# A change to a kernel

A Trainium2 kernel in raw Bass. Each change is traced through the code before it is run; then its result is given, and at the end why.

## The inputs

From the reference program:

~~~python
D_MODEL = 1024
BATCH = 1
SEQ = 512
DEPTH = 1
DEC_BATCH = 1
DEC_SEQ = 64
PAST_LEN = 128
CHUNK = 64
H_M = 4
HD_M = 128
D_M = H_M * HD_M
CONV_W = 4
H_FOX = 8
HD_FOX = 64
D_FOX = H_FOX * HD_FOX
FOX_BLOCK = 128
H_MEM = 4
HD_MEM = 128
D_MEM = H_MEM * HD_MEM
N_MEM = 256
N_BRANCH = 3
SPLIT_SIZES = (D_M, D_M, D_M, D_M, H_M, H_M, D_FOX, D_FOX, D_FOX, H_FOX, D_MEM, N_BRANCH * D_MODEL)
N_IN = 4 * D_M + 2 * H_M + 3 * D_FOX + H_FOX + D_MEM + N_BRANCH * D_MODEL
PEER_HEADS = 8
PEER_DQ = 256
N_KEYS = 128
N_EXPERTS = N_KEYS * N_KEYS
PEER_TOPK = 16
PEER_BLOCK = 256
EPS = 1e-6
kernel_name = 'hybrid_mlstm_fox_peer_stream'
~~~

The reference program's inputs, by name, type and shape:

~~~text
x_prompt: float32 [1, 512, 1024]
x_sample: float32 [1, 64, 1024]
mem_prompt: float32 [1, 256, 1024]
cache_fox_k: float32 [1, 1, 128, 8, 64]
cache_fox_v: float32 [1, 1, 128, 8, 64]
cache_fox_lf: float32 [1, 1, 128, 8]
state_mlstm_c: float32 [1, 1, 4, 128, 128]
state_mlstm_n: float32 [1, 1, 4, 128]
state_mlstm_m: float32 [1, 1, 4]
state_conv: float32 [1, 1, 3, 1024]
cache_mem_k: float32 [1, 1, 256, 4, 128]
cache_mem_v: float32 [1, 1, 256, 4, 128]
norm_mix: float32 [1, 1024]
w_in: float32 [1, 1024, 7184]
conv_w: float32 [1, 4, 1024]
conv_b: float32 [1, 1024]
b_m_i: float32 [1, 4]
b_m_f: float32 [1, 4]
norm_m_head: float32 [1, 512]
b_fox_f: float32 [1, 8]
norm_mem: float32 [1, 1024]
w_mem_kv: float32 [1, 1024, 1024]
w_up_m: float32 [1, 512, 1024]
w_up_f: float32 [1, 512, 1024]
w_up_c: float32 [1, 512, 1024]
w_out: float32 [1, 1024, 1024]
norm_ffn: float32 [1, 1024]
peer_wq: float32 [1, 1024, 2048]
peer_keys: float32 [1, 8, 2, 128, 128]
peer_u: float32 [1, 16384, 1024]
peer_v: float32 [1, 16384, 1024]
norm_final: float32 [1024]
~~~

## The kernel

This version passes the check below. Parts that the changes do not touch are left out, as marked.

~~~python
from contextlib import ExitStack
import concourse.bass as bass
from concourse import mybir
F32 = mybir.dt.float32
BF16 = mybir.dt.bfloat16
U32 = mybir.dt.uint32
ALU = mybir.AluOpType
ACT = mybir.ActivationFunctionType
AX = mybir.AxisListType
P = 128
D = 1024
KT = D // P
TP, TS = 512, 64
T = TP + TS
# ... lines 15 to 19 left out
FD = 64
# ... lines 21 to 24 left out
TOPK = 16
NHC = NPH * 2
NCH = 128
GRP = 4
NG = NCH // GRP
# ... lines 30 to 44 left out
U_WQ2 = U_OUT2 + KT
U_PEER = U_WQ2 + NHC
N_TWICE = KT + NHC
U_V = U_PEER + NCH
RAW, RING = 4, 8
MQ, MK, FQ, FK, CQ, MO = 0, 4, 8, 12, 16, 20
FILL_SLOTS = [MO + k for k in range(4)] + [FQ + k for k in range(12)]
PRE_TILES = 4
FV_BANKS = {2: 0, 3: 1, 0: 4, 1: 5}
TURN_AT = 18
N_PARTS = 16
PIECE = 8
H_PIECES = (N_PROJ - PRE_TILES) * 6 // HM
WARM_UP = 13
LEAD = 6
AHEAD = 2
GATE_SLOTS = 8
N_MEM_ITEMS = HC * NTT
PAIR_STEPS = 6
KEYS = T + PAST
C_MIX, C_FFN, C_FIN, C_MEM, C_HEAD, C_CW, C_CB, C_ZB, C_IB = 0, 8, 16, 24, 32, 36, 68, 76, 77
N_PAR = 78
NSP = P
NST = TOPK * NPH
NX = P // 2
ND = NST + NX
# ... lines 71 to 77 stand in the diff
BODY = RING
J_G = 7
GT = 8
V_LAST = 4
Y_PIECES = ((0, 1), (1, 1), (2, 2), (4, 2), (6, 2))
FIN_ADDS = {4: (1,), 5: (2, 3), 6: (4, 5), 7: (6, 7)}
G_BODY = 6
TBLK = GT * G_BODY
NBLK = TD // TBLK
N_STEP = TD // GT
N_VLOW = 4
LAG = 2
J_END = J_G + NBLK
EXP_AT, TURN_TK = 7, 3
PIECES = 8
N_TK = 21
NCAND = 5 * TOPK
N_HB = 4
A_STEPS = 4 * (NHC // 2)
OUT_BANKS = (0, 1, 4, 5)
DVE_FIRST = 4
LOW_A = {3: U_WQ + 2, 5: U_WQ + 4, 7: U_WQ + 6}
NBK = 6
DOTS_WQ, DOTS_AT = 12, 4
FETCH_AT = U_WQ2 + RING - 1
# ... lines 103 to 107 left out
GG = 2 * GRP
LAST_ON = NCH - BODY
# ... lines 110 to 132 left out
def blocks_of(kind, qi):
    if kind == "fox" and qi == 4:
        return [(TS, P), (0, TS)]
    return [(b * P, P) for b in range(columns(kind, qi) // P)]
def own(hh):
    return slice(FD * hh, FD * hh + FD)
def pair_base(hp):
    return N_MEM_ITEMS + 2 * NTT * (hp - 1) if hp else 3
def norms_before(t):
    if t < PRE_TILES:
        return 0
    if t > N_PROJ:
        return HM
    h, first = (t - PRE_TILES) // 3, (t - PRE_TILES) % 3 == 0
    return max(h - 1, 0) if first else h
def fill_index(x):
    return x + 2 * norms_before(x // 2)
def norm_index(h):
    return 2 * (PRE_TILES + 3 * (h + 1) + 1 + h)
def gate_pieces(i):
    n, first, total = (HF + HC) * NTT, 6 * N_PROJ + LEAD, 6 * N_GATE - LEAD - AHEAD
    return range(first + (AHEAD if i else 0) + total * i // n, first + AHEAD + total * (i + 1) // n)
def gate_halves(i):
    return [p // 3 for p in gate_pieces(i) if p % 3 == 2]
# ... lines 157 to 162 stand in the diff
        return 0
    if d < NFT * DOTS_EARLY:
        return 5 + d * 40 // (NFT * DOTS_EARLY)
    if s - RG < DOTS_BEFORE:
        return 45 + (d - NFT * DOTS_EARLY) * 3 // 8
    if s - RG < dots_until(N_STEP):
        return J_G * BODY - 1 + (s - RG - DOTS_BEFORE) // DOTS_STEP * BODY // G_BODY
    return J_END * BODY - 1 + (s - RG - dots_until(N_STEP)) // 3
def acc_slot(j):
    return CQ + j % 4
def merged_count(j):
    return 4 * (j // 2) + 3 + j % 2
def program(nc, a, o):
    ctx = ExitStack()
    with ctx:
        BASE = (nc.sbuf_base + 63) // 64 * 64
        used = [BASE]
        def place(name, offset, shape, dt):
            return nc.alloc_sbuf_tensor_at(name, shape, dt, offset=offset)
        def sb(name, shape, dt):
            size = 2 if dt == BF16 else 4
            n = size
            for x in shape[1:]:
                n *= x
            t = place(name, used[0], shape, dt)
            used[0] += (n + 31) // 32 * 32
            return t
# ... lines 190 to 193 left out
        ACT_HI = used[0]
# ... lines 195 to 202 left out
        causal_at = used[0]
# ... lines 204 to 206 left out
        iota_at = used[0]
# ... lines 208 to 216 left out
        ARENA = used[0]
# ... lines 218 to 224 left out
        used[0] = ARENA + 24 * T * 4
        V0 = used[0]
        mv = sb("mv", [P, NTT, 512], F32)
        fv = sb("fv", [P, NTT, 512], F32)
        k_even = place("k_even", V0, [P, 2, 2, KEYS], BF16)
        q_even = place("q_even", V0 + 4 * KEYS * 2, [P, 2, 2, T], BF16)
        k_odd = place("k_odd", ARENA + CQ * T * 4, [P, 3, KEYS], BF16)
        q_odd = place("q_odd", ARENA + CQ * T * 4 + 3 * KEYS * 2, [P, 2, 2, T], BF16)
        mg_hi = place("mg_hi", V0, [P, KT, T], BF16)
        mg_lo = place("mg_lo", V0 + KT * T * 2, [P, KT, T], BF16)
        mem_hi = place("mem_hi", V0, [P, KT, NMEM], BF16)
        mem_lo = place("mem_lo", V0 + 4096, [P, KT, NMEM], BF16)
        raw_hi = place("raw_hi", V0 + 8192, [P, KT, T], BF16)
        raw_lo = place("raw_lo", V0 + 8192 + KT * T * 2, [P, KT, T], BF16)
# ... lines 239 to 244 left out
        W0 = used[0]
        wk = sb("wk", [P, 5, T], F32)
        R0 = used[0]
# ... lines 248 to 250 left out
        cum_at = used[0]
        cum = sb("cum", [P, 704], F32)
        c_row = sb("c_row", [4, T], F32)
        cum3 = place("cum3", used[0] - T * 4, [P, 704], BF16)
# ... lines 255 to 274 left out
        assert used[0] <= nc.sbuf_usable_end, used[0] - nc.sbuf_usable_end
        xg_hi = place("xg_hi", V0 + 2 * KT * T * 2, [P, KT, T], BF16)
        xg_lo = place("xg_lo", V0 + 3 * KT * T * 2, [P, KT, T], BF16)
        GSB = P * TBLK * 4
        used[0] = ACT_HI
        h_hi = sb("h_hi", [P, KT, TD], BF16)
        h_lo = sb("h_lo", [P, KT, TD], BF16)
        eqA = place("eqA", ACT_HI, [P, 2, TOPK, P], BF16)
        iota16A = place("iota16A", ACT_HI + 8192, [P, TOPK, P], BF16)
        assert ACT_HI + 8192 + 4096 <= used[0]
        tripA = sb("tripA", [P, 3, NA], F32)
        best = sb("best", [P, NPH, TOPK], F32)
        bi = sb("bi", [P, NPH, TOPK], U32)
        ab = sb("ab", [P, 2, NPH, TOPK], U32)
        topf3 = place("topf3", used[0], [P, 2, TOPK, LH], BF16)
        topf = sb("topf", [P, 2, TOPK, NPH], BF16)
        abf3 = place("abf3", used[0], [P, 2, TOPK, LH], BF16)
        abf = sb("abf", [P, 2, TOPK, NPH], BF16)
        gs = sb("gs", [P, 2, NFT * NPH + LH], F32)
        assert used[0] <= ACT_HI + 2 * KT * T * 2
        used[0] = ARENA
        sqA = sb("sqA", [P, KT, NA], F32)
        qrA = place("qrA", ARENA, [P, 2, NA], F32)
        used[0] = ARENA + 2 * NA * 4
        candA = sb("candA", [P, NPH, NCAND], F32)
        candB = sb("candB", [P, NPH, NCAND], F32)
        sqB = sb("sqB", [P, 3, TD], F32)
        hA = sb("hA", [P, KT, NA], F32)
        hB = sb("hB", [P, N_HB, TD], F32)
        S3 = sb("S3", [P, NHC // 2, NKEY], F32)
        rest = sb("rest", [P, NHC // 2, NKEY], F32)
        qrB = sb("qrB", [P, 2, TD], F32)
        rowA = sb("rowA", [P, NA], F32)
        rowB = sb("rowB", [P, TD], F32)
        top = sb("top", [P, NFT, NHC, TOPK], F32)
        topi = sb("topi", [P, NFT, NHC, TOPK], U32)
        top3 = sb("top3", [P, NHC // 2, TOPK], F32)
        topi3 = sb("topi3", [P, NHC // 2, TOPK], U32)
        keys = sb("keys", [P, NHC, NKEY], F32)
        assert used[0] <= V0
        gsb = place("gsb", ARENA, [P, 2, P, TBLK], F32)
        LATE = ARENA + 2 * GSB
        used[0] = LATE
        hb = sb("hb", [P, 2, TD], F32)
        FREED = used[0]
        tripB = sb("tripB", [P, 3, TD], F32)
# ... lines 321 to 333 stand in the diff
        x_rep = sb("x_rep", [P, D], F32)
        accX = place("accX", used[0] - D * 4, [P, D], F32)
        rowi = sb("rowi", [P, ND], U32)
        share = sb("share", [P, ND], F32)
        rowf = place("rowf", used[0], [P, ND], F32)
        wsp = sb("wsp", [P, ND], F32)
        sel = sb("sel", [P, NX], F32)
        dots = place("dots", causal_at, [P, ND], F32)
# ... lines 342 to 356 stand in the diff
        gd = nc.dram_tensor("gd", (NBK, P, NCH, TBLK), F32, kind="Internal").ap()
        hd = nc.dram_tensor("hd", (NG, P, GRP, TD), F32, kind="Internal").ap()
        gz = nc.dram_tensor("gz", (N_GATE, P, T), F32, kind="Internal").ap()
        raw_loaded = [sem(f"raw_loaded{i}") for i in range(RAW)]
        hi_ready, lo_ready, unit_used = sem("hi_ready"), sem("lo_ready"), sem("unit_used")
        mem_in, x_in, par_in, small_in, cw_in = sem("mem_in"), [sem(f"x_in{i}") for i in range(4)], sem("par_in"), sem("small_in"), sem("cw_in")
        keys_in = sem("keys_in")
        consts, filled = sem("consts"), sem("filled")
        n_sq, n_add, n_ssq, n_rms, n_inv = sem("n_sq"), sem("n_add"), sem("n_ssq"), sem("n_rms"), sem("n_inv")
        n_scaled, n_hi, n_lo = sem("n_scaled"), sem("n_hi"), sem("n_lo")
        t_evac, nat_evac, memk_evac = sem("t_evac"), sem("nat_evac"), sem("memk_evac")
        row_dve, row_act, c_turned, cS_ready = sem("row_dve"), sem("row_act"), sem("c_turned"), sem("cS_ready")
        tails_kept, mn_split = sem("tails_kept"), sem("mn_split")
        xs_ready, conv_step, conv_y, conv_done = sem("xs_ready"), sem("conv_step"), sem("conv_y"), sem("conv_done")
        early_out, late_out, conv_out, state_out = sem("early_out"), sem("late_out"), sem("conv_out"), sem("state_out")
        m_bn, m_bc, m_s, m_arg, m_exp, m_mask = sem("m_bn"), sem("m_bc"), sem("m_s"), sem("m_arg"), sem("m_exp"), sem("m_mask")
        m_sw, m_acc, m_act, m_dve, m_ssq = sem("m_sw"), sem("m_acc"), sem("m_act"), sem("m_dve"), sem("m_ssq")
        m_kt, m_st = sem("m_kt"), sem("m_st")
        nb_sq, nb_hi, nb_dve, mo_sig = sem("nb_sq"), sem("nb_hi"), sem("nb_dve"), sem("mo_sig")
        f_hi, f_lo, f_cum = sem("f_hi"), sem("f_lo"), sem("f_cum")
        cum_put, cum_kept, cum_zero, cum_split = sem("cum_put"), sem("cum_kept"), sem("cum_zero"), sem("cum_split")
        a_sc, a_max, a_neg, a_exp = sem("a_sc"), sem("a_max"), sem("a_neg"), sem("a_exp")
        a_rcp, a_norm, a_tr, a_pt = sem("a_rcp"), sem("a_norm"), sem("a_tr"), sem("a_pt")
        a_pv, a_oh, a_ol = sem("a_pv"), sem("a_oh"), sem("a_ol")
# ... lines 381 to 390 left out
        h_written = [sem("h_written0"), sem("h_written1")]
# ... lines 392 to 395 left out
        rows_in = [sem(f"rows_in{i}") for i in range(RG)]
        dot_done, acts_done, wsp_done = sem("dot_done"), sem("acts_done"), sem("wsp_done")
# ... lines 398 to 412 left out
        def _(sp):
# ... lines 414 to 425 left out
            for n in range(U_OUT2 // RAW * RAW, U_PEER):
                load(a["units"][n if n < U_OUT2 else n - N_TWICE], n % RAW, False, n - RAW + 1)
            with sp.Fori(0, NCH // RAW) as i:
                for k in range(RAW):
                    load(a["u_units"][i * RAW + k], (U_PEER + k) % RAW, False, i * RAW + (U_PEER + k - RAW + 1))
            def load_g(s, b):
                sp.dma_start(Gb[b][:, :, :, :].rearrange("e b c t -> e b (c t)"),
                             gd[:, :, bass.ds(s * GG, GG), :].rearrange("b e c t -> e b (c t)")).then_inc(g_in[b], 16)
            for k in range(RAW):
                load(a["v_units"][LAST_ON + k], (U_V + k) % RAW, False, U_V + k - RAW + 1)
            sp.wait_ge(paired, 1)
            for b in range(2):
                sp.wait_ge(b_written[b], NBK // 2 * PIECES * 16)
            load_g(NCH // GG - 1, 0)
            for k in range(RAW, BODY):
                load(a["v_units"][LAST_ON + k], (U_V + k) % RAW, False, U_V + k - RAW + 1)
# ... lines 442 to 451 left out
        def _(pool):
# ... lines 453 to 464 left out
                pool.affine_select(out=m[:, :], in_=m[:, :], compare_op=ALU.not_equal, fill=1.0, base=0,
                                   pattern=[[-1, P]], channel_multiplier=1).then_inc(consts, 1)
            pool.affine_select(out=causal[:, :], in_=causal[:, :], compare_op=ALU.is_ge, fill=0.0, base=0,
                               pattern=[[1, P]], channel_multiplier=-1).then_inc(consts, 1)
            pool.affine_select(out=maskneg[:, :], in_=maskneg[:, :], compare_op=ALU.is_ge, fill=-1e30, base=0,
                               pattern=[[-1, P]], channel_multiplier=1).then_inc(consts, 1)
            def low_half(n, k):
                pool.wait_ge(hi_ready, n + 1)
                pool.tensor_tensor(w_lo[:, k % RING, :], raw[:, k % RAW, :], w_hi[:, k % RING, :],
                                   ALU.subtract).then_inc(lo_ready, 1)
            def scaled_rows_a():
                pool.wait_ge(r2_kept, 1)
                pool.tensor_tensor(hA[:, :, :], xT[:, :, TD:T], rowA[:, :].unsqueeze(1).broadcast_to((P, KT, NA)),
                                   ALU.mult).then_inc(xr_ready, 1)
            def scaled_row(k):
                pool.wait_ge(r2_kept, 2)
                if k >= N_HB:
                    pool.wait_ge(h_low, k - N_HB + 1)
                pool.tensor_tensor(hB[:, k % N_HB, :], xT[:, k, 0:TD], rowB[:, :], ALU.mult).then_inc(xr_ready, 1)
            def scaled_low(k):
                pool.wait_ge(h_high, k + 1)
                pool.wait_ge(h_scaled, KT + k + 1)
                pool.tensor_tensor(h_lo[:, k, :], hB[:, k % N_HB, :], h_hi[:, k, :], ALU.subtract).then_inc(h_low, 1)
# ... lines 488 to 496 stand in the diff
                low_half(n, n)
            with pool.Fori(1, U_WQ // RING) as i:
                for k in range(RING):
                    low_half(i * RING + k, k)
            for n in range(U_WQ // RING * RING, U_PEER + RING):
                if n in LOW_A.values():
                    continue
                if n - 1 in LOW_A.values():
                    pool.wait_ge(lo_ready, n)
                low_half(n, n)
                if n == U_WQ + RING + 3:
                    scaled_rows_a()
                k = n - (U_WQ2 + RING + 2)
                if 0 <= k < KT:
                    scaled_row(k)
                if 2 <= k < KT + 2:
# ... lines 513 to 529 stand in the diff
                    pool.wait_ge(b_hot, (c // BODY - J_G) * G_BODY + min(max(c % BODY, 1), G_BODY) + (1 if c < J_END * BODY - 2 else 0))
                if c + RING < NCH:
                    low_half(U_PEER + RING + c, U_PEER + RING + c)
                for s in [s for s in range(fetched, ND) if row_chunk(s) == c]:
                    if s == NST:
                        pool.wait_ge(rows_known, 2)
                    fetch(s, (dot_done, s - RG + 1))
                if NCH <= c + RING < NCH + N_VLOW:
                    low_half(U_PEER + RING + c, U_PEER + RING + c)
            for c in range(NCH):
                fetch_v(n_main(c), v_rows, rowi[:, c:c + 1])
                if c % 2:
                    fetch_v(n_comb(c // 2), v_rows, rowi[:, NST + c // 2:NST + c // 2 + 1])
        @block.scalar
        def _(act):
            for i in range(4):
                rows = slice(i * KT // 4, (i + 1) * KT // 4)
                act.dma_start(xT[:, rows, :], a["xT"][:, rows, :]).then_inc(x_in[i], 16)
                if i == 0:
                    act.dma_start(raw[:, 0, :], a["units"][0]).then_inc(raw_loaded[0], 16)
            act.dma_start(raw[:, 1, :], a["units"][1]).then_inc(raw_loaded[1], 16)
            def load_small():
                act.wait_ge(cum_zero, 1)
                act.dma_start(cum[32:40, TP:TP + PAST], a["lf_past"]).then_inc(small_in, 16)
                act.dma_start(c0[:, :, :], a["c0"]).then_inc(small_in, 16)
                act.dma_start(n0[:, :], a["n0"]).then_inc(small_in, 16)
                act.dma_start(m0[:, :], a["m0"].rearrange("a h -> h a")).then_inc(small_in, 16)
                act.dma_start(m0b[:, :], a["m0"].broadcast_to((P, HM))).then_inc(small_in, 16)
                act.dma_start(kc[:, :, :], a["kc"]).then_inc(small_in, 16)
                act.dma_start(vc[:, :, :], a["vc"]).then_inc(small_in, 16)
                act.dma_start(kpast[:, :, :], a["kpast"]).then_inc(small_in, 16)
                act.dma_start(vpast[:, :], a["vpast"]).then_inc(small_in, 16)
            def square(x, sq, ready=None, tiles=range(KT)):
                for k in tiles:
# ... lines 564 to 566 left out
            def root(i, out, sums):
                act.activation(warm[:, i:i + 1], epsb[:, 0:1], ACT.Sqrt)
                act.wait_ge(n_ssq, i + 1)
                act.activation(out, sums, ACT.Sqrt, bias=epsb[:, 0:1], scale=1.0 / D).then_inc(n_rms, 1)
# ... lines 571 to 584 left out
            for k in range(KT):
                act.wait_ge(x_in[k // (KT // 4)], 16)
                act.activation(raw_hi[:, k, :], xT[:, k, :], ACT.Copy, scale=par[:, C_MIX + k:C_MIX + k + 1]).then_inc(x_hi, 1)
# ... lines 588 to 633 left out
            def gate_rows():
# ... lines 635 to 637 left out
                act.activation(trow[:, :], trow[:, :], ACT.Exp, scale=-1.0).then_inc(row_act, 1)
# ... lines 639 to 690 left out
            def head_roots(h):
                for half in range(2):
                    act.wait_ge(m_ssq, 2 * h + half + 1)
                    act.activation(wk[:, 4, half * HALF:(half + 1) * HALF], ps[:, 6 + half, 0:HALF], ACT.Sqrt,
                                   bias=epsb[:, 0:1], scale=1.0 / P).then_inc(fill_evac, 1)
# ... lines 696 to 699 left out
            for h in range(HM):
                x0 = 2 * PRE_TILES + h * (H_PIECES // 3)
                for j in range(5):
                    q = 5 * h + j
                    n = TP - P * j if j < 4 else TS
                    rows = P if j < 4 else TS
                    act.wait_ge(m_arg, q + 1)
                    buf = wk[0:rows, j % 2, 0:n]
                    act.activation(buf, buf, ACT.Exp).then_inc(m_exp, 1)
                    if j == 0:
                        act.wait_ge(m_dve, N_MD * h + 1)
                        act.activation(sm[:, 0, :], ps[:, 3, 0:TS], ACT.Exp, bias=m0b[:, h:h + 1]).then_inc(m_act, 1)
                        act.activation(wk[:, 2, 0:TP], ps[:, 4, :], ACT.Exp, scale=-1.0).then_inc(m_act, 1)
                        act.activation(wk[:, 2, TP:T], ps[:, 3, TS:2 * TS], ACT.Exp, scale=-1.0).then_inc(m_act, 1)
# ... lines 714 to 777 left out
            def pair_high(hp, step):
                hh, what = step // 3, step % 3
                mine = own(hh)
                if what < 2:
                    rows = mine if what == 0 else own(1 - hh)
                    k1 = keys_of(hp, hh, 0)
                    act.activation(k1[rows, 0:T], proj[mine, FK + hp, :], ACT.Copy)
                    act.activation(k1[rows, T:KEYS], kpast[mine, hp, :], ACT.Copy).then_inc(f_hi, 1)
# ... lines 786 to 795 left out
            for i in range(len(items)):
# ... lines 797 to 801 left out
                act.activation(wk[0:n, i % 2, 0:cols], ps[0:n, i % 2, 0:cols], ACT.Exp,
                               bias=st[0:n, i % 2, 0:1], scale=scale_of(kind),
# ... lines 804 to 850 left out
            def out_high_a(k):
                act.wait_ge(x2_ready, k + 1)
                act.activation(xg_hi[:, k, TD:T], xT[:, k, TD:T], ACT.Copy, scale=par[:, C_FFN + k:C_FFN + k + 1]).then_inc(n_hi, 1)
# ... lines 854 to 862 left out
            def keep_half(q):
                at = slice(q // (NHC // 2) * HP, (q // (NHC // 2) + 1) * HP)
                act.wait_ge(s_ready, q // 2 * 2 + 2)
                act.activation(S3[at, q % (NHC // 2), :], ps[at, 6 + q // 2 % 2, q % 2 * NKEY:(q % 2 + 1) * NKEY],
# ... lines 867 to 880 left out
            for k in range(KT):
                act.activation(hA[:, k, :], hA[:, k, :], ACT.Copy, scale=par[:, C_FFN + k:C_FFN + k + 1]).then_inc(h_scaled, 1)
            def square_slot(k):
                return 1 + (k - 1) % 2 if k else 0
            def out_high(k):
                act.wait_ge(x2_ready, KT + k + 1)
                act.activation(xg_hi[:, k, 0:TD], xT[:, k, 0:TD], ACT.Copy, scale=par[:, C_FFN + k:C_FFN + k + 1]).then_inc(n_hi, 1)
# ... lines 888 to 899 left out
            for q in range(NHC):
                n = U_WQ2 + q
# ... lines 902 to 908 left out
                if 0 <= k < KT:
# ... lines 910 to 913 left out
                    act.activation(h_hi[:, k, :], h, ACT.Copy, scale=g).then_inc(h_high, 1)
                    act.wait_ge(h_high, k + 1)
                    act.activation(h, h, ACT.Copy, scale=g).then_inc(h_scaled, 1)
            def chunk(j, k, first=False, keep=False):
                act.wait_ge(unit_used, j * BODY + (U_PEER + k + 1))
                if keep:
                    act.activation(Hb[k // GRP][:, k % GRP, :], ps[:, k % 2, 0:TD], ACT.Gelu_apprx_tanh).then_inc(gelu_done, 1)
                    high_half(None, U_PEER + k, j * 32 + 16 * ((U_PEER + RING + k) // RAW + 1))
                    return
                if not (first and k < 2):
                    act.wait_ge(h_written[k % 2], j * (16 * BODY // 2) + 16 * (k // 2))
                act.activation(hb[:, k % 2, :], ps[:, k % 2, 0:TD], ACT.Gelu_apprx_tanh).then_inc(gelu_done, 1)
                high_half(None, U_PEER + k, j * 32 + 16 * ((U_PEER + RING + k) // RAW + 1))
                act.wait_ge(gelu_done, j * BODY + (k + 1))
                act.dma_start(hd[bass.ds(j * (BODY // GRP) + k // GRP, 1), :, k % GRP, :].rearrange("o e t -> (o e) t"),
                              hb[:, k % 2, :]).then_inc(h_written[k % 2], 16)
            def write_piece(blk, b, piece, evacuated):
                rows = slice(piece * (NCH // PIECES), (piece + 1) * (NCH // PIECES))
                act.wait_ge(b_evac, evacuated)
                act.dma_start(gd[bass.ds(blk, 1), :, rows, :].rearrange("o e c t -> (o e) (c t)"),
                              gsb[:, b, rows, :].rearrange("e c t -> e (c t)")).then_inc(b_written[b], 16)
            def two_bodies(it, first=False, last=False, turn=False):
                for b in range(2):
                    for k in range(BODY):
# ... lines 938 to 942 left out
                        if 1 <= k <= G_BODY:
                            s, at = b * G_BODY + k - 1, (k - 1) * GT
                            act.wait_ge(b_prod, it * (2 * G_BODY) + (s + 1))
                            act.activation(gsb[:, b, :, at:at + GT].rearrange("p k u -> p u k"),
                                           ps[:, 2 + 2 * (s % 2):4 + 2 * (s % 2), :].rearrange("p a (u k) -> p (a u) k", k=P),
                                           ACT.Copy).then_inc(b_evac, 1)
                            if turn and s == (X_TURN - 2) % (2 * G_BODY):
                                act.wait_ge(dot_done, NST)
# ... lines 951 to 956 left out
                chunk(0, k, first=True)
            with act.Fori(1, EXP_BODY) as j:
                for k in range(BODY):
                    chunk(j, k)
            for k in range(BODY):
                chunk(EXP_BODY, k)
                if k == EXP_AT:
                    act.wait_ge(tk, (NFT + 1) * N_TK)
                    for t, cols in ((0, slice(0, NST)), (1, slice(NST, ND))):
                        act.activation(tripA[:, 2, cols], tripA[:, 2, cols], ACT.Exp, scale=rA[:, 1, t:t + 1])
                    for t in range(NFT - 1):
                        cols = slice(t * P, (t + 1) * P)
                        last = act.activation(tripB[:, 2, cols], tripB[:, 2, cols], ACT.Exp, scale=rB[:, 1, t:t + 1])
                    last.then_inc(tk_exp, 1)
            with act.Fori(EXP_BODY + 1, J_G) as j:
                for k in range(BODY):
                    chunk(j, k)
            two_bodies(0, first=True)
            for it in range(1, NBK // 2):
                two_bodies(it, turn=it == (X_TURN - 2) // (2 * G_BODY))
            two_bodies(NBK // 2, last=True)
            def w_high(c, slot):
                act.wait_ge(w_mul, c + 2)
# ... lines 980 to 985 stand in the diff
                act.dma_start(Hb[b][:, :, :].rearrange("e c t -> e (c t)"),
                              hd[bass.ds(g - 2, 1)].rearrange("o e c t -> (o e) (c t)")).then_inc(h_in[b], 16)
# ... lines 988 to 995 stand in the diff
            w_high(GRP, GRP)
            def v_body(i, g, last=False):
                for k in range(RING):
                    act.wait_ge(unit_used, i * RING + (U_V - RING + k + 1))
                    high_half(None, U_V + k, i * (16 * RING // RAW) + 16 * ((U_V + k) // RAW + 1))
                    if k % 2:
                        w_high(i * RING + (k - 3), (k - 3) % RING)
                    if k == 1:
                        load_h(i * 2 + 1, 1)
                        if not last:
                            load_g(i + 1, g)
                    if k == 5 and not last:
                        load_h(i * 2 + 2, 0)
            with act.Fori(0, NCH // RING // 2 - 1) as i:
                for b in range(2):
                    v_body(i * 2 + (1 + b), b)
            v_body(NCH // RING - 1, 0, last=True)
            w_high(NCH - 2, RING - 2)
            square(xT, fin_sq, lambda k: (acc_done, 6 if k < 4 else k + 4))
            root(4, tot[:, 0, :], ps[:, 0:NTT, 0:1].rearrange("p a b -> p (a b)"))
        @block.vector
        def _(dve):
            def norm(i, x, col, rs, h, hi, lo):
# ... lines 1019 to 1146 left out
            assert parts[0] == N_PARTS
# ... lines 1148 to 1169 left out
            def split_cum(part):
# ... lines 1171 to 1182 left out
                else:
                    assert n_split[0] == N_SPLIT
            for h in range(HM):
                md = N_MD * h
                dve.wait_ge(m_bn, h + 1)
                def argument(j):
                    q = 5 * h + j
                    n = TP - P * j if j < 4 else TS
                    rows = P if j < 4 else TS
                    src = ps[0:rows, 2, P * j:TP] if j < 4 else ps[0:rows, 3, 0:TS]
                    if q >= 2:
                        dve.wait_ge(m_acc, q - 1)
                    dve.tensor_scalar(wk[0:rows, j % 2, 0:n], src, cS[0:rows, j, h:h + 1], 0.0, ALU.add,
                                      ALU.min).then_inc(m_arg, 1)
                def weigh(j):
                    q = 5 * h + j
                    n = TP - P * j if j < 4 else TS
                    rows = P if j < 4 else TS
                    buf = wk[0:rows, j % 2, :]
                    dve.wait_ge(m_exp, q + 1)
                    dve.tensor_tensor(buf[:, 0:rows], buf[:, 0:rows], causal[0:rows, 0:rows], ALU.mult).then_inc(m_mask, 1)
                    dve.wait_ge(m_mask, q + 1)
                    dve.wait_ge(m_s, q + 1)
                    dve.scalar_tensor_tensor(out=buf[:, 0:n], in0=ps[0:rows, j % 2, 0:n], scalar=SQRT_HM,
# ... lines 1207 to 1267 left out
            def cum_rows(hp):
                dve.wait_ge(cum_kept, 1)
                for hh in range(2):
                    rows = own(1 - hh)
                    last = dve.tensor_copy(keys_of(hp, hh, 1)[rows, :], cum_k[rows, :])
                last.then_inc(f_cum, 1)
            def pair_low(hp, step):
                hh, what = step // 3, step % 3
                mine, rows = own(hh), own(1 - hh)
# ... lines 1277 to 1281 left out
                elif what == 1:
                    dve.tensor_copy(queries_of(hp, hh, 1)[rows, :],
                                    pick3[rows, 0, 2 * hp + hh:2 * hp + hh + 1].broadcast_to((FD, T))).then_inc(f_lo, 1)
                else:
                    q1 = queries_of(hp, hh, 0)
                    dve.tensor_tensor(q1[rows, :], proj[mine, FQ + hp, :], q1[mine, :], ALU.subtract).then_inc(f_lo, 1)
# ... lines 1288 to 1360 left out
            dve.tensor_copy(iota16A[:, :, :], iota[:, 0:TOPK].unsqueeze(2).broadcast_to((P, TOPK, P)))
# ... lines 1362 to 1397 left out
            def pairs_of(i, n, vals, idx, topf_, abf_, eq_, ramp_, trip_, beside=None):
# ... lines 1399 to 1404 left out
                size = n * TOPK
                lists = vals.rearrange("p (h c) a -> p h c a", c=2)
                places = abf_[:, :, :, :].rearrange("p c k h -> p c (k h)").unsqueeze(2).broadcast_to((P, 2, TOPK, size))
                ramp = ramp_[:, :, 0:size].unsqueeze(1).broadcast_to((P, 2, TOPK, size))
                keys_ = topf_[:, :, :, :].rearrange("p c a h -> p (c a) h").unsqueeze(2).broadcast_to((P, 2 * TOPK, TOPK, n))
                eq_keys = eq_[:, :, :, :].rearrange("p c a (k h) -> p (c a) k h", h=n)
                step(dve.tensor_copy(topf_[:, :, :, :], idx.rearrange("p (h c) a -> p c a h", c=2)))
                for at, a0, na in ((0, 0, 2), (2, 2, 2), (3, 4, 4), (4, 8, 8)):
                    nb = TOPK if at == 0 else TOPK // na
                    shape = (P, n, na, nb)
                    ins = dve.tensor_tensor(candA[:, 0:n, at * TOPK:at * TOPK + na * nb].rearrange("p h (a b) -> p h a b", a=na),
                                            lists[:, :, 0, a0:a0 + na].unsqueeze(3).broadcast_to(shape),
                                            lists[:, :, 1, 0:nb].unsqueeze(2).broadcast_to(shape), ALU.add)
                step(ins)
                top16(step, lambda x: candA[:, x, :], lambda x: candB[:, x, :], lambda x: best[:, x, :],
                      lambda x: bi[:, x, :], n)
                code, first, second = bi[:, 0:n, :], ab[:, 0, 0:n, :], ab[:, 1, 0:n, :]
                step(dve.tensor_scalar(second, code, 4, None, ALU.logical_shift_right))
                step(dve.tensor_scalar(code, code, 15, 16, ALU.bitwise_and, ALU.bitwise_or))
                step(dve.tensor_tensor(code, code, second, ALU.logical_shift_left))
                step(dve.tensor_scalar(first, code, 5, None, ALU.logical_shift_right), False)
                step(dve.tensor_scalar(code, code, 31, None, ALU.bitwise_and))
                step(dve.tensor_tensor(code, code, second, ALU.logical_shift_right))
                step(dve.tensor_scalar(second, code, 15, None, ALU.bitwise_and))
                step(dve.tensor_copy(abf_[:, :, :, :], ab[:, :, 0:n, :].rearrange("p c h k -> p c k h")))
                step(dve.tensor_tensor(eq_[:, :, :, :], places, ramp, ALU.is_equal))
                step(dve.tensor_tensor(eq_keys, eq_keys, keys_, ALU.mult))
                for m in (8, 4, 2):
                    step(dve.tensor_tensor(eq_[:, :, 0:m, :], eq_[:, :, 0:m, :], eq_[:, :, m:2 * m, :], ALU.add))
                step(dve.tensor_tensor(trip_[:, 0:2, :], eq_[:, :, 0, :], eq_[:, :, 1, :], ALU.add))
                step(dve.tensor_tensor(trip_[:, 2, :].rearrange("p (k h) -> p h k", h=n), best[:, 0:n, :],
                                       best[:, 0:n, 0:1].broadcast_to((P, n, TOPK)), ALU.subtract))
                assert k2[0] == (i + 1) * N_TK
            tok = ps[:, 6:8, :].rearrange("p a b -> p (a b)")
            def dot(s):
                if s == 0:
# ... lines 1441 to 1448 stand in the diff
                                         op0=ALU.mult, op1=ALU.add).then_inc(soft, 1)
                dve.wait_ge(soft, n)
                dve.tensor_copy(rowi[:, cols], rowf[:, cols]).then_inc(rows_known, 1)
            def out_low(k):
                dve.wait_ge(n_hi, 3 * KT + k + 1)
                dve.scalar_tensor_tensor(out=xg_lo[:, k, 0:TD], in0=xT[:, k, 0:TD], scalar=par[:, C_FFN + k:C_FFN + k + 1],
                                         in1=xg_hi[:, k, 0:TD], op0=ALU.mult, op1=ALU.subtract).then_inc(n_lo, 1)
            def add_square_b(k):
                dve.wait_ge(n_sq, 3 * KT + k + 1)
                if k > 1:
                    dve.wait_ge(n_add, (KT - 1) * 3 + k - 1)
                dve.tensor_tensor(sqB[:, 0, :], sqB[:, 0, :], sqB[:, 1 + (k - 1) % 2, :], ALU.add).then_inc(n_add, 1)
            def out_b(j):
                dve.wait_ge(unit_used, U_OUT2 + j + 1)
                dve.tensor_tensor(xT[:, j, 0:TD], ps[:, OUT_BANKS[j % 4], 0:TD], xT[:, j, 0:TD], ALU.add).then_inc(x2_ready, 1)
                if j:
                    out_low(j - 1)
                if j >= 2:
                    add_square_b(j - 1)
            def out_beside(step):
                if step in OUT_AT:
                    out_b(OUT_AT.index(step))
                if step == OUT_LAST:
# ... lines 1472 to 1477 left out
            for q in range(NHC):
# ... lines 1479 to 1481 left out
                if 0 <= q - DOTS_AT < DOTS_WQ:
                    dot(q - DOTS_AT)
            dve.tensor_copy(iota2[:, :, :], iota[:, :].unsqueeze(2).broadcast_to((P, P, 2)))
            dve.tensor_copy(iota16[:, :, :], iota[:, 0:TOPK].unsqueeze(2).broadcast_to((P, TOPK, P)))
# ... lines 1486 to 1488 left out
            for i in range(1, NFT + 1):
                def dot_beside(step):
                    if step in DOT_STEPS:
                        dot(DOTS_WQ + (i - 1) * DOTS_EARLY + DOT_STEPS.index(step))
                if i == 1:
                    pairs_of(1, LH, top3[:, :, :], topi3[:, :, :], topf3, abf3, eq3, iota16, tripA[:, :, NST:ND], dot_beside)
                    rows_of(slice(NST, ND), 2)
# ... lines 1496 to 1498 left out
            EARLY_DONE = DOTS_WQ + NFT * DOTS_EARLY
# ... lines 1500 to 1502 left out
            shares = [(gs[:, :, 0:NB_].rearrange("p c (a h) -> p c a h", h=NPH),
                       tripB[:, 2, :].rearrange("p (a k h) -> p a h k", k=TOPK, h=NPH)),
                      (gs[:, :, NB_:NB_ + NPH].unsqueeze(2), tripA[:, 2, 0:NST].rearrange("p (k h) -> p h k", h=NPH).unsqueeze(1)),
                      (gs[:, :, NB_ + NPH:NB_ + NPH + LH].unsqueeze(2),
                       tripA[:, 2, NST:ND].rearrange("p (k h) -> p h k", h=LH).unsqueeze(1))]
# ... lines 1508 to 1514 left out
            outs = [shares[0][1], share[:, 0:NST].rearrange("p (k h) -> p h k", h=NPH).unsqueeze(1),
                    share[:, NST:ND].rearrange("p (k h) -> p h k", h=LH).unsqueeze(1)]
# ... lines 1517 to 1524 left out
            for c in range(2):
                dve.wait_ge(tk_turned, c + 1)
                dve.tensor_copy(pair[:, c, 0:TD], ps[:, 2 + c, 0:TD])
            dve.wait_ge(tk_turned, 3)
            dve.tensor_copy(pair[:, 2, 0:TD], ps[:, 4, 0:TD]).then_inc(soft, 1)
            dve.wait_ge(soft, 6)
            dve.tensor_tensor(pair[:, 3, 0:TD], ps[:, 4, 0:TD], pair[:, 2, 0:TD], ALU.subtract).then_inc(paired, 1)
            dve.wait_ge(paired, 1)
            lanes = iota2[:, :, :].unsqueeze(1).broadcast_to((P, GT // 2, P, 2))
            def one_hots(s):
                c = s % 2
                def of(row):
                    cols = pair[:, row, s * GT:(s + 1) * GT]
                    return cols.rearrange("p (g u) -> p g u", u=2).unsqueeze(2).broadcast_to((P, GT // 2, P, 2))
                if s >= 2:
                    dve.wait_ge(b_prod, s - 1)
                dve.tensor_tensor(hot1[:, c, :, :, :], lanes, of(0), ALU.is_equal).then_inc(b_col, 1)
                dve.tensor_tensor(hot2[:, c, :, :, :], lanes, of(1), ALU.is_equal)
                dve.wait_ge(b_col, s + 1)
                dve.tensor_tensor(hot_hi[:, c, :, :, :], hot1[:, c, :, :, :], of(2), ALU.mult)
                dve.tensor_tensor(hot_lo[:, c, :, :, :], hot1[:, c, :, :, :], of(3), ALU.mult).then_inc(b_hot, 1)
            for i in range(N_STEP):
                one_hots(i)
                for s in range(dots_until(i), dots_until(i + 1)):
                    dot(s)
            for s in range(dots_until(N_STEP), ND):
                dot(s)
            def unit_low(c):
                dve.wait_ge(hi_ready, U_V + c + 1)
                if c == N_VLOW:
                    dve.wait_ge(lo_ready, U_V + N_VLOW)
                dve.tensor_tensor(w_lo[:, (U_V + c) % RING, :], raw[:, (U_V + c) % RAW, :], w_hi[:, (U_V + c) % RING, :],
                                  ALU.subtract).then_inc(lo_ready, 1)
# ... lines 1558 to 1565 stand in the diff
                    dve.wait_ge(acts_done, 1)
                    dve.tensor_tensor(wsp[:, :], acts[:, :], share[:, :], ALU.mult).then_inc(wsp_done, 1)
                    dve.wait_ge(wsp_done, 1)
                row = row_of(n_main(s))
                if s:
                    dve.scalar_tensor_tensor(out=accS[:, :], in0=row, scalar=wsp[:, s:s + 1], in1=accS[:, :],
                                             op0=ALU.mult, op1=ALU.add).then_inc(comb_done, 1)
                else:
                    dve.tensor_scalar(accS[:, :], row, wsp[:, 0:1], None, ALU.mult).then_inc(comb_done, 1)
            def x_combine(i):
                row = row_of(n_comb(i))
                w = wsp[:, NST + i:NST + i + 1]
                if i:
                    dve.scalar_tensor_tensor(out=accX[:, :], in0=row, scalar=w, in1=accX[:, :],
                                             op0=ALU.mult, op1=ALU.add).then_inc(comb_done, 1)
                else:
                    dve.tensor_scalar(accX[:, :], row, w, None, ALU.mult).then_inc(comb_done, 1)
            def w_low(p):
                slot = 2 * p % RING
                dve.wait_ge(w_hi_done, 2 * p + 2)
                dve.tensor_tensor(W_lo[:, slot:slot + 2, :], wb[p % 2][:, :, :], W_hi[:, slot:slot + 2, :],
                                  ALU.subtract).then_inc(w_lo_done, 2)
            def gated(p):
                g, k, s, ks, c = 2 * p // GRP, 2 * p % GRP, 2 * p // GG, 2 * p % GG, (2 * p + LAST_ON) % NCH
                if 2 * p < BODY:
                    dve.wait_ge(gelu_done, LAST_ON + 2 * p + 2)
# ... lines 1592 to 1600 left out
                dve.tensor_tensor(out[:, :, 0:NBK, :], h[:, :, 0:NBK, :],
                                  Gb[s % 2][:, :, ks:ks + 2, :].rearrange("p b k t -> p k b t"), ALU.mult)
                dve.tensor_tensor(out[:, :, NBK:NBLK, :], h[:, :, NBK:NBLK, :],
# ... lines 1604 to 1641 left out
        def _(pe):
# ... lines 1643 to 1647 left out
            def tile(slot, rhs_hi, rhs_lo, bank, kts=KT, width=P, c0_=0, n=HALF, halves=2, ready=None, split=n_lo, beside=()):
                for k in range(kts):
                    for at, do in beside:
                        if at == k:
# ... lines 1652 to 1846 left out
            def att_scores(i):
# ... lines 1848 to 1866 left out
                at = cols - n if qi < 4 else 0
                pe.matmul(out[:, at:at + n], identb[0:n, 0:n], maskneg[0:n, 0:n], start=False,
# ... lines 1869 to 1879 left out
            def att_out(i):
# ... lines 1881 to 1888 left out
                rows = FD if kind == "fox" else P
                for b, (s0, ns) in enumerate(blocks):
# ... lines 1891 to 1896 left out
                    last = pe.matmul(ps[r0:r0 + rows, 4 + x % 2, 0:n], v, wk[0:ns, 2 + i % 2, b * P:b * P + n],
# ... lines 1898 to 1951 left out
            def key_scores_a(q):
# ... lines 1953 to 1958 left out
                at = slice(q // (NHC // 2) * HP, (q // (NHC // 2) + 1) * HP)
                pe.matmul(ps[at, 6 + p % 2, cols], qrA[:, q % 2, 0:NX], keys[:, q, :], start=True,
# ... lines 1961 to 2020 left out
            for q in range(NHC):
                n = U_WQ2 + q
# ... lines 2023 to 2036 left out
            def chunk(j, k, first=False):
                pe.wait_ge(lo_ready, j * BODY + (U_PEER + k + 1))
                if not (first and k < 2):
                    pe.wait_ge(gelu_done, j * BODY + (k - 1))
                tile((U_PEER + k) % RING, lambda x: h_hi[:, x, :], lambda x: h_lo[:, x, :], k % 2, n=TD, halves=1).then_inc(unit_used, 1)
# ... lines 2042 to 2081 left out
            pe.wait_ge(dot_done, ND)
# ... lines 2083 to 2101 left out
            for d in range(KT):
# ... lines 2103 to 2108 left out
                if d == 3:
                    pe.wait_ge(comb_done, ND)
# ... lines 2111 to 2114 left out
                    for e in range(KT):
                        ins = pe.transpose(ps[:, e // 4, e % 4 * P:(e % 4 + 1) * P], accS[:, e * P:(e + 1) * P], ident[:, :])
# ... lines 2117 to 2135 left out
def kernel(**x):
# ... lines 2137 to 2141 left out
    assert x["x_prompt"].shape == (1, TP, D) and x["x_sample"].shape == (1, TS, D)
# ... lines 2143 to 2150 left out
    bounds = np.cumsum([0, 512, 512, 512, 512, HM, HM, 512, 512, 512, HF, 512, NB * D])
    mq, mk, mv, mo, mi, mf, fq, fk, fv, ff, cq, gates = [w_in[:, s:e] for s, e in zip(bounds[:-1], bounds[1:])]
    small = np.zeros((D, P), f32)
# ... lines 2154 to 2166 left out
    assert units.shape == (U_PEER - N_TWICE, P, 1024)
# ... lines 2168 to 2174 left out
    ins = {
        "units": units,
        "u_units": x["peer_u"][0].reshape(NCH, P, KT, P).transpose(0, 3, 2, 1).reshape(NCH, P, 1024),
        "v_units": x["peer_v"][0].reshape(NCH, P, D),
        "u_rows": x["peer_u"][0],
# ... lines 2180 to 2201 left out
    def rows(v):
        return v.transpose(2, 1, 0).reshape(v.shape[2], -1)
    y, fk = rows(r["y"]), rows(r["fk"])
    heads = (HF, FD)
    out = (
        y[:TP].reshape(1, TP, D), y[TP:].reshape(1, TS, D),
# ... lines 2208 to 2210 left out
        rows(r["conv_p"]).reshape(1, 1, 3, D),
# ... lines 2212 to 2216 left out
        rows(r["conv_s"]).reshape(1, 1, 3, D),
    )
    return tuple(np.ascontiguousarray(v) for v in out)
~~~

## The check

Each version is built for the chip and then run in the instruction-level simulator with its race detector on. The run must end, and the outputs must be finite and agree with the reference within bounds. A version can fail by a data race, a semaphore race, a deadlock, NaN or inf, wrong values, a read of memory that it has not written, or a refusal by the build. The simulator fills memory that was never written with NaN and refuses most reads of bytes that still belong to an earlier tile. The race detector takes semaphore waits and drains, with what follows from them, as order. Queue order serves between TensorE's matmuls and transposes, except in the row-tile case below; on another engine it does not order a compute instruction's write after an earlier compute instruction's read, whatever the distance. It also counts as data races, when nothing orders them, two engines on one PSUM bank and 32-partition quadrant, reads included; two matmuls from different row tiles of one tiling mode into one bank and quadrant; and two Pool instructions in which different Q7 cores both read or both write the same 16 partitions, the cores being counted from each operand's start partition. A wait on an engine's compute instruction covers its earlier compute instructions. Most reads of SBUF or PSUM bytes last written under another tensor's name are refused, padding included.

## Change 1, to the kernel above

~~~diff
--- before.py
+++ after.py
@@ -71,7 +71,7 @@
 T0 = T - NSP
 TD = T0 - NX
 NA = T - TD
-RG = 6
+RG, RG_WQ = 7, 6
 NFT = 4
 HP = P // 2
 LH = NPH // 2
@@ -157,6 +157,14 @@
 DOTS_BEFORE = DOTS_WQ + NFT * DOTS_EARLY + DOTS_EXP + DOTS_WAIT
 def dots_until(i):
     return DOTS_BEFORE + DOTS_STEP * i
+def row_slot(s):
+    n = RG_WQ + DOTS_WQ
+    return s % RG_WQ + RG - RG_WQ if s < n else (s - n) % RG
+def row_turn(s):
+    n = RG_WQ + DOTS_WQ
+    if s < n:
+        return s // RG_WQ
+    return (s - n) // RG + (n // RG_WQ if row_slot(s) >= RG - RG_WQ else 0)
 def row_chunk(s):
     d = s - RG - DOTS_WQ
     if d < 0:
@@ -321,13 +329,13 @@
         eq3 = place("eq3", used[0], [P, 2, TOPK, HP], BF16)
         eq = sb("eq", [P, 2, TOPK, P], BF16)
         iota16 = sb("iota16", [P, TOPK, P], BF16)
-        pair = sb("pair", [P, 4, TD], BF16)
+        pair = place("pair", ACT_HI + 2 * KT * TD * 2, [P, 4, TD], BF16)
         hot1 = sb("hot1", [P, 2, GT // 2, P, 2], BF16)
         hot2 = sb("hot2", [P, 2, GT // 2, P, 2], BF16)
         hot_hi = sb("hot_hi", [P, 2, GT // 2, P, 2], BF16)
         hot_lo = sb("hot_lo", [P, 2, GT // 2, P, 2], BF16)
         iota2 = sb("iota2", [P, P, 2], BF16)
-        TOP = V0 + 4 * KT * T * 2
+        TOP = V0 + 4 * KT * T * 2 - (RG - RG_WQ) * D * 4
         assert used[0] <= TOP
         used[0] = TOP
         rows = sb("rows", [P, RG, D], F32)
@@ -342,15 +350,15 @@
         acts = place("acts", causal_at + ND * 4, [P, ND], F32)
         assert causal_at + 2 * ND * 4 == iota_at + P * 4
         assert used[0] <= nc.sbuf_usable_end, used[0] - nc.sbuf_usable_end
-        used[0] = FREED
+        used[0] = LATE
+        accS = sb("accS", [P, D], F32)
         Gb = [sb("Gb0", [P, NBK, GG, TBLK], F32), place("Gb1", ACT_HI, [P, NBK, GG, TBLK], F32)]
         Hb = [sb("Hb0", [P, GRP, TD], F32), place("Hb1", ACT_HI + 2 * KT * TD * 2, [P, GRP, TD], F32)]
         W_hi = sb("W_hi", [P, RING, TD], BF16)
         W_lo = sb("W_lo", [P, RING, TD], BF16)
         wb = [sb(f"wb{p}", [P, 2, TD], F32) for p in range(2)]
-        accS = sb("accS", [P, D], F32)
         assert NBK * GG * TBLK * 4 <= 2 * KT * TD * 2 and 2 * KT * TD * 2 + GRP * TD * 4 <= 2 * KT * T * 2
-        assert FREED + (NBK * GG * TBLK + GRP * TD) * 4 <= FREED + 3 * TD * 4 + 2 * TOPK * P * 2 + TOPK * P * 2
+        assert LATE + D * 4 + (NBK * GG * TBLK + GRP * TD) * 4 <= FREED + 3 * TD * 4 + 2 * TOPK * P * 2 + TOPK * P * 2
         assert used[0] <= TOP
         fin_y = place("fin_y", ARENA, [P, KT, T], F32)
         fin_sq = place("fin_sq", ARENA + GSB, [P, KT, T], F32)
@@ -488,9 +496,9 @@
             def fetch(s, free=None):
                 if free is not None:
                     pool.wait_ge(*free)
-                pool.indirect_dma_start(out=rows[:, s % RG, :], out_offset=None, in_=a["u_rows"],
+                pool.indirect_dma_start(out=rows[:, row_slot(s), :], out_offset=None, in_=a["u_rows"],
                                         in_offset=bass.IndirectOffsetOnAxis(ap=rowi[:, s:s + 1], axis=0))\
-                    .then_inc(rows_in[s % RG], 16)
+                    .then_inc(rows_in[row_slot(s)], 16)
             pool.wait_ge(lo_ready, DVE_FIRST)
             pool.wait_ge(n_add, 2 * (KT - 1))
             for n in range(DVE_FIRST, RING):
@@ -513,17 +521,17 @@
                     scaled_low(k - 2)
                 if n == FETCH_AT:
                     pool.wait_ge(rows_known, 1)
-                    for s in range(RG):
+                    for s in range(RG_WQ):
                         fetch(s)
                 x = n - (U_WQ2 + RING + DOTS_AT + 1)
                 if 0 <= x < DOTS_WQ:
-                    fetch(RG + x, (dot_done, x + 1))
-            fetched = RG + U_PEER - (U_WQ2 + DOTS_AT + 1)
+                    fetch(RG_WQ + x, (dot_done, x + 1))
+            fetched = RG_WQ + U_PEER - (U_WQ2 + DOTS_AT + 1)
             def fetch_v(n, table, index):
                 pool.wait_ge(*((comb_done, n - RG + 1) if n >= RG else (dot_done, ND + n - RG + 1)))
-                pool.indirect_dma_start(out=rows[:, (ND + n) % RG, :], out_offset=None, in_=table,
+                pool.indirect_dma_start(out=rows[:, row_slot(ND + n), :], out_offset=None, in_=table,
                                         in_offset=bass.IndirectOffsetOnAxis(ap=index, axis=0))\
-                    .then_inc(rows_in[(ND + n) % RG], 16)
+                    .then_inc(rows_in[row_slot(ND + n)], 16)
             v_rows = a["v_units"].rearrange("c e d -> (c e) d")
             for c in range(NCH):
                 if J_G * BODY <= c < J_END * BODY:
@@ -980,6 +988,8 @@
                 act.activation(W_hi[:, slot:slot + 2, :], wb[slot // 2 % 2][:, :, :], ACT.Copy).then_inc(w_hi_done, 2)
             for k in range(BODY):
                 chunk(J_END, k, keep=True)
+            for b in range(2):
+                act.wait_ge(h_written[b], 8 * LAST_ON)
             act.wait_ge(dot_done, ND)
             act.activation(acts[:, :], dots[:, :], ACT.Gelu_apprx_tanh).then_inc(acts_done, 1)
             def load_h(g, b):
@@ -988,8 +998,6 @@
             def load_g(s, b):
                 act.dma_start(Gb[b][:, :, :, :].rearrange("e b c t -> e b (c t)"),
                               gd[:, :, bass.ds((s - 1) * GG, GG), :].rearrange("b e c t -> e b (c t)")).then_inc(g_in[b], 16)
-            for b in range(2):
-                act.wait_ge(h_written[b], 8 * LAST_ON)
             w_high(0, 0)
             w_high(2, 2)
             load_h(2, 0)
@@ -1441,8 +1449,8 @@
                     dve.wait_ge(tok_turned, 1)
                 if s == NST:
                     dve.wait_ge(x_kept, 2)
-                dve.wait_ge(rows_in[s % RG], 16 * (s // RG + 1))
-                dve.tensor_tensor_reduce(out=rows[:, s % RG, :], in0=rows[:, s % RG, :], in1=tok, scale=1.0, scalar=0.0,
+                dve.wait_ge(rows_in[row_slot(s)], 16 * (row_turn(s) + 1))
+                dve.tensor_tensor_reduce(out=rows[:, row_slot(s), :], in0=rows[:, row_slot(s), :], in1=tok, scale=1.0, scalar=0.0,
                                          op0=ALU.mult, op1=ALU.add, accum_out=dots[:, s:s + 1]).then_inc(dot_done, 1)
             def rows_of(cols, n):
                 dve.scalar_tensor_tensor(out=rowf[:, cols], in0=tripA[:, 0, cols], scalar=float(NKEY), in1=tripA[:, 1, cols],
@@ -1558,8 +1566,8 @@
             def row_of(n):
                 if n:
                     dve.wait_ge(comb_done, n)
-                at = (ND + n) % RG
-                dve.wait_ge(rows_in[at], 16 * ((ND + n) // RG + 1))
+                at = row_slot(ND + n)
+                dve.wait_ge(rows_in[at], 16 * (row_turn(ND + n) + 1))
                 return rows[:, at, :]
             def combine(s):
                 if s == 0:
~~~

### Trace

1. The diff, in order.
 - RG 6→7, new RG_WQ=6.
 - New `row_slot`/`row_turn`; `row_chunk` keeps RG.
 - `pair` moves to ACT_HI+2·KT·TD·2. TOP falls by 4096, and `rows` has 7 slots.
 - accS moves to LATE, ahead of Gb0, Hb0, W_hi, W_lo and wb.
 - `fetch` uses the new slot. The first fetches and the x loop use RG_WQ, as does `fetched`. `fetch_v` uses the new slot.
 - ACT's h_written waits move ahead of the acts activation.
 - `dot` and `row_of` use the slot and turn.

2. Sizes. NX=64, NST=128, ND=192, TD=384 and NA=192. NHC=16 and DOTS_WQ=12, so `n` in `row_slot` is 18.

3. Slot map. Rows 0..5 take slots 1..6, as do rows 6..11 and 12..17. Row 18 takes slot 0, row 19 slot 1, row 24 slot 6 and row 25 slot 0. Hence rows 6..17 replace the row six earlier, row 18 is the first in slot 0, and rows from 19 on replace the row seven earlier (19 replaces 12, 25 replaces 18).

4. Are the turns right? Slot 1 has rows 0, 6, 12, 19 with turns 0, 1, 2 and 0+18//6=3, so waits of 16, 32, 48 and 64. Slot 0 has rows 18 and 25 with turns 0 and 1. Slot 6 has rows 5, 11, 17, 24 with turns 0, 1, 2 and 3. Each count matches its fetches.

5. Space. GSB=24576, so LATE=ARENA+49152. V0=ARENA+55296, and TOP=ARENA+55296+36864−4096=ARENA+88064. From LATE: accS 4096, Gb0 9216, Hb0 6144, W_hi and W_lo 6144 each, wb 6144, total 37888, ending at ARENA+87040. The one-hot layout: hb 3072, tripB 4608, eq 8192, iota16 4096, four hot arrays 16384, iota2 512, total 36864, ending at ARENA+86016. Both are below TOP. The other assertion compares 19456 with 3072+16896=19968 and holds. The end of `rows` does not move.

6. Does slot 0 overwrite live data? It covers ARENA+88064..92160, the tail of xg_lo, which the WQ2 matmuls read. Its first fetch, row 18, has row_chunk d=18−7−12=−1 and so c=0. Ahead of it Pool runs `low_half(U_PEER + RING + c, ...)`, which waits hi_ready U_PEER+9. That unit's high half is issued in ACT's `chunk(0, 0)` after `act.wait_ge(unit_used, j * BODY + (U_PEER + k + 1))`. Unit U_PEER follows all WQ2 units on TensorE, so this reuse closes.

7. `pair` takes 3072 bytes from ACT_HI+12288, over tripA (2304), best (512) and half of bi. Its first write follows `dve.wait_ge(tk_turned, c + 1)`. The transposes consume the finished tripB shares, but the exact soft wait lies in lines left out. The tripA reads feeding `share` belong to the same preceding block; which of them carries the increment is not printed. No failure is shown.

8. Hb1 starts at the same offset as `pair`. Its first write is the keep chunk k=4 of J_END on ACT. Before that, two_bodies has waited for b_prod over 4·12=48=N_STEP products, each of which needs the b_hot of that step, whose instruction is the last to read `pair`. Closed. The same chain covers W_hi and wb over the hot arrays.

9. accS now lies over hb and 1024 bytes of tripB. DVE's first write follows `dve.wait_ge(acts_done, 1)`. ACT now waits h_written[b] ≥ 8·120=960=60·16 on both semaphores before that activation, so every DMA out of hb has landed. Moving the waits earlier depends only on DMAs already issued, so no cycle comes of it. Gb0 starts at FREED+1024, clear of hb.

10. Fetches in the WQ2 part. `fetch(RG_WQ + x, (dot_done, x + 1))` at x=0 fetches row 6 after dot 0, the owner of slot 1. The largest n is U_PEER+RING−1, so x reaches 16−1−5=10: row 16, slot 5, after dot 10, its owner. `fetched` = 6+16−5 = 17, which agrees. Row 17 is thus left to the chunk loop.

11. Row 17 in the chunk loop uses `fetch(s, (dot_done, s - RG + 1))`, that is dot_done ≥ 17−7+1 = 11. That count means dots 0..10 are done. Row 17 is still below 18, so it goes to slot 17%6+1=6, owned by row 11. Dot 11 reads and also overwrites that slot (`out=rows[:, row_slot(s), :], in0=rows[:, row_slot(s), :]`), and its completion is dot_done=12. The wait is one short. With RG=6 the same expression gave 12.

12. Does another wait cover dot 11? row_chunk(17) has d=−2, hence chunk 0. The only Pool wait there is hi_ready U_PEER+9, which leads to ACT's chunk 0 and to TensorE's first PEER unit. TensorE's printed waits there are on lo_ready and, past the first two, gelu_done; none is on dot_done. On DVE dot 11 is issued at q=15, after the left-out lines of that trip, so even an order on that trip's earlier work would not include it. The WQ2 lines of TensorE and ACT are partly left out, but no printed line orders dot 11 before chunk 0.

13. The same omission touches rows_in[6]: dot 11 waits for 32 there, and fetch 17 raises it unordered with that wait. The Trainium skill's DMA page warns that two DMAs in flight on one semaphore can satisfy a wait early. The write into slot 6 conflicts with dot 11's access before that DMA's increment lands, so the memory conflict is met first.

14. Later fetches. Row 18 waits dot_done 12 with a fresh slot. Row 19 waits 13, and its owner is row 12. Row 191 waits 185, and its owner is row 184. `fetch_v` at n=0 waits ND−6=186, and its owner is row 185; n=7 waits comb_done 1. All are exact, so row 17 is the single mismatch.

15. Weighing. Layout, turns and late reuse close, apart from the unprinted soft wait of step 7. The certain arithmetic fault is fetch 17 writing slot 6 after dot 10 where dot 11 is required. Unless a left-out dependency orders it, the race detector should report the indirect DMA against dot 11. The semaphore form of the fault ranks second.

Verdict before the run: it fails with a data race (chance of passing: 12 in 100).

### Result

The version failed with a data race.

~~~text
RaceCondition: Single-core race (core 0)
WRITE(rows_165) without proper synchronization with prior op WRITE(rows_165) that updates rows_in6 to 32, but this WRITE only waited on rows_in6 >= 16. Both are SDMA packets (numbered per (queue, engine) ring, over the whole run, in the order their producers registered them): prior is packets on SWDGE queue 0 (qPoolDynamic) engines 0,1,2,3,4,5,6,7,8,9,10,11,12,13,14,15 (#11 on engine 0); current is packets on SWDGE queue 0 (qPoolDynamic) engines 0,1,2,3,4,5,6,7,8,9,10,11,12,13,14,15 (#17 on engine 0): same ring (engine 0), but no packet from #11 up to (not including) #17 carries DMB or WB, and [cut]
Prior Instruction I-669 :  PL DMACopy out=[dt.float32@rows_165_set+6144:[[7168, 128], [1, 1024]]] in=[dt.float32@in_u_rows_set:[[1024, 16384], [1, 1024]], dt.uint32@rowi_168_set+11:[[192, 128], [1, 1]], R[Pool_last_index_667]] queue=qPoolDynamic mode=Copy oob_is_err=True cce_op=AluOpType.bypass single_packet=False ant_dge_precooked=False  update:S[rows_in6]+=16
Current Instruction I-708 :  PL DMACopy out=[dt.float32@rows_165_set+6144:[[7168, 128], [1, 1024]]] in=[dt.float32@in_u_rows_set:[[1024, 16384], [1, 1024]], dt.uint32@rowi_168_set+17:[[192, 128], [1, 1]], R[Pool_last_index_706]] queue=qPoolDynamic mode=Copy oob_is_err=True cce_op=AluOpType.bypass single_packet=False ant_dge_precooked=False  update:S[rows_in6]+=16
~~~

## Trying a fix

Step 11 found this fault. The message pairs I-669, row 11 (rowi_168_set+11), with I-708, row 17 (rowi_168_set+17), both in slot 6; I-708 waited only on rows_in6 >= 16, row 5's count. The chunk loop must require dot_done 12 for row 17.

~~~diff
--- before.py
+++ after.py
@@ -542,5 +542,5 @@
                     if s == NST:
                         pool.wait_ge(rows_known, 2)
-                    fetch(s, (dot_done, s - RG + 1))
+                    fetch(s, (dot_done, s - (RG_WQ if s < RG_WQ + DOTS_WQ else RG) + 1))
                 if NCH <= c + RING < NCH + N_VLOW:
                     low_half(U_PEER + RING + c, U_PEER + RING + c)
~~~

Row 17 now waits dot_done 12. Dot 11 itself waited rows_in[6] >= 32, so both the slot and the semaphore are ordered. Row 18 already waited for 12 in the same chunk, so no new cycle is expected; later counts and all addresses stay. The remaining risk is a fault hidden behind this one: pair over tripA, slot 0 over xg_lo, or accS over hb, where some orders rest on left-out lines. Chance of passing: 84 in 100.

The patched version passed the check.

The run confirms the single changed wait in the simulator; the patched version was not run on a chip. The patch cures the fault and adds no more order than needed: only row 17's wait moves, to dot_done 12, the count after its slot's owner. The seven slots and every new placement stay, and no part of the change is given up. The passing run does not isolate `pair`, slot 0 or accS, whose placements no run tested alone. The printed counts show no other place to mend.

## Why change 1 failed

A refill of a slot must wait for the dot that consumed the slot's previous row, so the distance in the wait may be no larger than the number of rows back to that previous row: here 6 up to row 17, and 7 from row 19 on. Before the change it was 6 throughout, and `s - RG + 1` served every row. The Trainium skill's DMA page gives the rule between two DMAs: the completion semaphore orders them, and a shared queue is no substitute. A chip is exposed to the refill replacing a row before its dot; not run on a chip.

The trace in hindsight. The forecast was right. Step 11 decided it, and its counts and those of steps 3, 4, 10 and 14 recompute. Steps 13 and 15 were off on which access the report would name: they expected the conflict with dot 11's access, and the message names the earlier DMA into the slot, from the same missing wait. Step 12 rested partly on left-out lines of TensorE and ACT; the result settles that nothing there ordered fetch 17 behind row 11's DMA. Step 13's second fault, the rows_in[6] race, goes in the patched version with the 12: the increment is then ordered after the wait it raced with. Step 7's open doubt on `pair` is settled for the simulator by the patched version, which keeps that placement.

To carry over. When a ring gets two periods in one kernel, recompute for each refill the slot's previous owner and the wait count, above all for the rows near the switch that a different loop issues.
